# A change to a kernel

A Trainium2 kernel in raw Bass. Each change is traced through the code before it is run; then its result is given, and at the end why.

## The inputs

From the reference program:

~~~python
D_MODEL = 1024
BATCH = 1
SEQ = 256
DEPTH = 2
DEC_BATCH = 8
DEC_SEQ = 1
PAST_LEN = 1024
PAGE_SIZE = 128
N_POOL_LAYERS = (DEPTH + 1) // 2
N_NSA_LAYERS = DEPTH // 2
POOL_WINDOWS = (2, 4, 8, 16)
N_POOL_GROUPS = len(POOL_WINDOWS)
POOL_GROUP = D_MODEL // N_POOL_GROUPS
POOL_BUF = max(POOL_WINDOWS) - 1
N_HEADS = 16
HEAD_DIM = D_MODEL // N_HEADS
N_KV_HEADS = 4
GQA = N_HEADS // N_KV_HEADS
CMP_BLOCK = 32
SLC_BLOCK = 64
SLC_TOPK = 16
WINDOW = 512
Q_BLOCK = 64
N_BRANCH = 3
KV_W = N_KV_HEADS * HEAD_DIM
Q_W = N_HEADS * HEAD_DIM
NSA_IN_COLS = Q_W + 6 * KV_W + N_BRANCH * N_HEADS
FORCE_BONUS = 1000.0
D_FF = 3584
N_EXPERTS = 8
TOP_K = 2
EPS = 1e-6
NEG = -1e30
kernel_name = 'pool_nsa_hybrid_decode_step'
_drawn_inputs = setup_inputs
def setup_inputs(seed: int = 0) -> dict:
    key = jax.random.key(seed)
    k = jax.random.split(key, 24)
    f32 = jnp.float32
    n_pages = PAST_LEN // PAGE_SIZE
    n_used = DEC_BATCH * n_pages
    n_phys = n_used + n_used // 4
    win_buf = min(WINDOW, PAST_LEN)
    def nrm(kk, shape, s):
        return jax.random.normal(kk, shape, f32) * s
    page_table = jax.random.permutation(k[5], n_phys)[:n_used].astype(jnp.int32).reshape(DEC_BATCH, n_pages)
    return {
        'x_prompt': nrm(k[0], (BATCH, SEQ, D_MODEL), 1.0),
        'x_sample': nrm(k[1], (DEC_BATCH, DEC_SEQ, D_MODEL), 1.0),
        'state_pool': nrm(k[2], (N_POOL_LAYERS, DEC_BATCH, POOL_BUF, D_MODEL), 1.0),
        'cache_kv': nrm(k[3], (N_NSA_LAYERS, n_phys, PAGE_SIZE, 4, N_KV_HEADS, HEAD_DIM), 1.0),
        'state_win': nrm(k[4], (N_NSA_LAYERS, DEC_BATCH, win_buf, 2, N_KV_HEADS, HEAD_DIM), 1.0),
        'page_table': page_table,
        'norm_mix': 1.0 + nrm(k[6], (DEPTH, D_MODEL), 0.05),
        'w_pool': nrm(k[7], (N_POOL_LAYERS, N_POOL_GROUPS, POOL_GROUP, POOL_GROUP), POOL_GROUP ** -0.5),
        'pool_scale': 0.5 + nrm(k[8], (N_POOL_LAYERS, D_MODEL), 0.05),
        'w_nsa_in': nrm(k[9], (N_NSA_LAYERS, D_MODEL, NSA_IN_COLS), D_MODEL ** -0.5),
        'w_cmp_k': (1.0 + nrm(k[10], (N_NSA_LAYERS, CMP_BLOCK, N_KV_HEADS), 0.1)) / CMP_BLOCK,
        'w_cmp_v': (1.0 + nrm(k[11], (N_NSA_LAYERS, CMP_BLOCK, N_KV_HEADS), 0.1)) / CMP_BLOCK,
        'w_nsa_out': nrm(k[12], (N_NSA_LAYERS, Q_W, D_MODEL), Q_W ** -0.5),
        'norm_ffn': 1.0 + nrm(k[13], (DEPTH, D_MODEL), 0.05),
        'w_ffn_gate': nrm(k[14], (N_POOL_LAYERS, D_MODEL, D_FF), D_MODEL ** -0.5),
        'w_ffn_up': nrm(k[15], (N_POOL_LAYERS, D_MODEL, D_FF), D_MODEL ** -0.5),
        'w_ffn_down': nrm(k[16], (N_POOL_LAYERS, D_FF, D_MODEL), D_FF ** -0.5),
        'w_router': nrm(k[17], (N_NSA_LAYERS, D_MODEL, N_EXPERTS), D_MODEL ** -0.5),
        'w_moe_gate': nrm(k[18], (N_NSA_LAYERS, N_EXPERTS, D_MODEL, D_FF), D_MODEL ** -0.5),
        'w_moe_up': nrm(k[19], (N_NSA_LAYERS, N_EXPERTS, D_MODEL, D_FF), D_MODEL ** -0.5),
        'w_moe_down': nrm(k[20], (N_NSA_LAYERS, N_EXPERTS, D_FF, D_MODEL), D_FF ** -0.5),
        'norm_final': 1.0 + nrm(k[21], (D_MODEL,), 0.05),
    }
def setup_inputs(seed=0):
    import zlib
    import numpy as np
    out = dict(_drawn_inputs(seed))
    spreads = {}
    factors = {'w_cmp_k': 8.0, 'w_cmp_v': 6.163}
    for name, (base, spread) in spreads.items():
        noise = np.random.default_rng([zlib.crc32(name.encode()), seed]).standard_normal(out[name].shape)
        drawn = base * np.exp(spread * noise) if base else spread * noise
        out[name] = __import__('jax').numpy.asarray(drawn.astype(out[name].dtype))
    for name, factor in factors.items():
        out[name] = (out[name] * factor).astype(out[name].dtype)
    return out
~~~

## The kernel

This version passes the check below. Parts that the changes do not touch are left out, as marked.

~~~python
from contextlib import ExitStack
import numpy as np
import concourse.bass as bass
from concourse import mybir
F32 = mybir.dt.float32
I32 = mybir.dt.int32
ALU = mybir.AluOpType
ACT = mybir.ActivationFunctionType
AX = mybir.AxisListType.X
P = 128
D = 1024
NC = D // P
TP = 256
TS = 8
T = TP + TS
# ... lines 16 to 19 left out
NH, NKV, GQA, HD = 16, 4, 4, 64
KVW = NKV * HD
QW = NH * HD
PAST = 1024
PAGE = 128
NPAGE = PAST // PAGE
CMP = 32
NCMP_P = TP // CMP
NCMP_D = PAST // CMP
# ... lines 29 to 35 left out
FG = 512
NG = DFF // FG
FS = FG // P
NSLOT = 7
TILE = NC * FG
# ... lines 41 to 43 left out
EXPERT_TILES = 3 * NG
USES_BEFORE = 4
SLOPES = np.exp2(-8.0 * np.arange(1, NH + 1, dtype=np.float32) / NH).astype(np.float32)
def constants():
# ... lines 48 to 64 left out
    kp, g, k2 = np.arange(2)[:, None, None], np.arange(4)[None, :, None], np.arange(2)[None, None, :]
# ... lines 66 to 85 left out
def const_columns():
    at, cols = 0, {}
# ... lines 88 to 91 left out
class Steps:
    def __init__(self, eng, sem):
        self.eng, self.sem, self.n, self.per, self.it = eng, sem, 0, 0, None
    def __call__(self, ins):
        ins.then_inc(self.sem, 1)
        self.n += 1
    def settle(self):
        if self.it is None:
            self.eng.wait_ge(self.sem, self.n)
        else:
            self.eng.wait_ge(self.sem, self.it * self.per + self.n)
# ... lines 103 to 111 left out
def build(nc, x_prompt, x_sample, state_pool, cache_kv, state_win, page_table, norm_mix, w_pool, pool_scale,
# ... lines 113 to 117 left out
    with ctx:
        def sb(name, shape, dt=F32):
            return ctx.enter_context(nc.sbuf_tensor(name, shape, dt))
        def sem(name):
            return ctx.enter_context(nc.semaphore(name))
        mm = nc.tensor.matmul
        tr = nc.tensor.transpose
        Q_SLOT0 = (EXPERT_TILES + 3) % NSLOT
        cols, n_const = const_columns()
        cst = sb("cst", [P, n_const])
        def K(name, rows=P):
            a, n = cols[name]
            return cst[0:rows, a:a + n]
        ident = K("ident")
        ones = K("ones")
        ring = sb("ring", [P, NSLOT, TILE])
        xT = sb("xT", [P, NC, T])
        hT = sb("hT", [P, NC, T])
# ... lines 136 to 140 left out
        rms = sb("rms", [P, T])
# ... lines 142 to 149 left out
        banks = ctx.enter_context(nc.psum_tensor("banks", [P, 8, 512], F32))
        def carve(base, *sizes):
            out, at = [], 0
            for n in sizes:
                out.append(base[:, at:at + n])
                at += n
            assert at <= base.shape[1], (at, base.shape)
            return out
        early = ring[:, 5:7, :].rearrange("p s n -> p (s n)")
        x_nat_f, xs_nat, st_nat, wpool_f, stT_f = carve(early, 2 * D, D, D, 2 * D, NC * TS * POOL_BUF)
# ... lines 160 to 162 left out
        sq_f, s2_f, s4_f, s8_f, s16_f, pl_f, pool_out, edge_f, ssum_f = carve(
            arena[:, :], NC * T, 8 * TP, 6 * TP, 4 * TP, 2 * TP, NC * T, D, 30, 16)
        sq = sq_f.rearrange("p (c t) -> p c t", c=NC)
        s2, s4, s8, s16 = (a.rearrange("p (c t) -> p c t", t=TP) for a in (s2_f, s4_f, s8_f, s16_f))
        pl = pl_f.rearrange("p (c t) -> p c t", c=NC)
        ssum = ssum_f.rearrange("p (c b) -> p c b", c=2)
        _, hid_f, sg_f = carve(arena[:, :], NC * T, 2 * FS * T, 2 * T)
# ... lines 170 to 178 stand in the diff
        zkv = zkv_f.rearrange("p (c t) -> p c t", c=12)
        KC_, VC_, KS_, VS_, KW_, VW_ = range(6)
        qT = qT_f.rearrange("p (a g t) -> p a g t", a=2, g=GQA)
        qz = qz_f.rearrange("p (a b m) -> p a b m", a=2, b=TS)
        qa = qa_f.rearrange("p (a m) -> p a m", a=2)
        kcz = kcz_f.rearrange("p (a k n) -> p a k n", a=2, k=2)
        kvn = kvn_f.rearrange("p (j n) -> p j n", j=2)
        gn = gn_f.rearrange("p (j n) -> p j n", j=3)
        pcp = pcp_f.rearrange("p (i h n) -> p i h n", i=2, h=NH)
        kcp = kcp_f.rearrange("p (a n) -> p a n", a=2)
        vcp = vcp_f.rearrange("p (a n) -> p a n", a=2)
        vcz = vcz_f.rearrange("p (m n) -> p m n", m=8)
        gd = gd_f.rearrange("p (r h) -> p r h", r=3)
        pn = pn_f.rearrange("p (r b) -> p r b", r=2)
# ... lines 193 to 205 stand in the diff
        PsT_f, PwT_f, PcT, PnT_f = carve(qz_f, 1024, 512, 128, 256)
        PsT = PsT_f.rearrange("p (c m) -> p c m", c=8)
        PwT = PwT_f.rearrange("p (c m) -> p c m", c=4)
        PnT = PnT_f.rearrange("p (r m) -> p r m", r=2)
        (_, xn_f, xe_f, mh_f, msg, ynat, Pm_f, Gm_f, GT, lg_f, l2_f, eq_f, oh1_f, oh2_f, sel_f, gate_f,
         posx_f, gx_f, one, ovr, items_f, yout_f) = carve(
            arena[:, :], NC * T, NTC * D, NC * CAP, 2 * FS * CAP, FS * CAP, D, T, T, T, 24, 24, 24, 24, 24,
# ... lines 213 to 219 left out
        posx, gx = (a.rearrange("p (j r e) -> p j r e", j=NTC, r=3) for a in (posx_f, gx_f))
        posc, gxc = (a.rearrange("p (j c) -> p j c", j=NTC) for a in (posx_f, gx_f))
        yout = yout_f.rearrange("p (j d) -> p j d", j=3)
        items = sb("items", [1, MAXI + 1], I32)
        n_items = sb("n_items", [1, 1], I32)
        eps = sb("eps", [P, 1])
        consts_in, vecs_in, xin, xsin, states_in, wpool_in, router_in, wgates_in, wcmp_in, pages_in = (
# ... lines 227 to 233 stand in the diff
                             "wb_ready"))
        sq_ready, ms_ready, rms_ready, h_ready = (sem(n) for n in ("sq_ready", "ms_ready", "rms_ready", "h_ready"))
        po_ps, po_sb, pooled, mixed, pool_added = (sem(n) for n in ("po_ps", "po_sb", "pooled", "mixed", "pool_added"))
        gu_ps, silu_done, hid_done, down_ps, ffn_added = (sem(n) for n in (
            "gu_ps", "silu_done", "hid_done", "down_ps", "ffn_added"))
        proj_ps, proj_act, proj_dve, nat_ps, nat_act, nat_dve, gates_ps, gate_e, gates_ready = (sem(n) for n in (
            "proj_ps", "proj_act", "proj_dve", "nat_ps", "nat_act", "nat_dve", "gates_ps", "gate_e", "gates_ready"))
        qz_zero, qz_ready, cp_ready, vcp_ps, vcp_sb, rep_ps, vcz_ready, cs_ps, cs_in, cs_exp, cs_w, pcT_ps, pcT_sb = (
            sem(n) for n in ("qz_zero", "qz_ready", "cp_ready", "vcp_ps", "vcp_sb", "rep_ps", "vcz_ready", "cs_ps",
                             "cs_in", "cs_exp", "cs_w", "pcT_ps", "pcT_sb"))
        kt_ps, kt_act, kt_dve, sc_done, comp_ps, kc_sb, kc_used = (sem(n) for n in (
            "kt_ps", "kt_act", "kt_dve", "sc_done", "comp_ps", "kc_sb", "kc_used"))
        dec_read, dec_max, dec_exp, imp_in, imp_ps, gd_ps, dprob = (sem(n) for n in (
            "dec_read", "dec_max", "dec_exp", "imp_in", "imp_ps", "gd_ps", "dprob"))
        ps_ps, ps_in, ps_max, ps_exp, pw_ready, pt_ps, pt_sb, pv_done, o_sb = (sem(n) for n in (
            "ps_ps", "ps_in", "ps_max", "ps_exp", "pw_ready", "pt_ps", "pt_sb", "pv_done", "o_sb"))
        vcn_ps, vcn_sb, pdt_ps, pdt_sb, od_ps, od_sb, wo_ps, wo_added = (sem(n) for n in (
            "vcn_ps", "vcn_sb", "pdt_ps", "pdt_sb", "od_ps", "od_sb", "wo_ps", "wo_added"))
        xn_ps, xn_act, xn_dve, lg_ps, top_gap, top_exp, sel_ready, pos_ps, table_ready = (sem(n) for n in (
            "xn_ps", "xn_act", "xn_dve", "lg_ps", "top_gap", "top_exp", "sel_ready", "pos_ps", "table_ready"))
        P_ready, G_ready, xe_ps, xe_sb, mgu_ps, msilu, mhid, mdn_ps = (sem(n) for n in (
            "P_ready", "G_ready", "xe_ps", "xe_sb", "mgu_ps", "msilu", "mhid", "mdn_ps"))
        gt_ps, gt_sb, yn_sb, so_ps, so_added, yt_ps, yt_act, yt_dve, y_stored = (sem(n) for n in (
            "gt_ps", "gt_sb", "yn_sb", "so_ps", "so_added", "yt_ps", "yt_act", "yt_dve",
            "y_stored"))
        od_nat, odt_ps = sem("od_nat"), sem("odt_ps")
        ident_in = sem("ident_in")
        dve_steps, eps_ready, wq_ready = sem("dve_steps"), sem("eps_ready"), sem("wq_ready")
# ... lines 262 to 267 left out
        def slot_view(s, shape):
            if shape == "up":
                return ring[:, s, :].rearrange("p (c f) -> p c f", c=NC)
            return ring[:, s, :].rearrange("p (q n) -> p q n", q=FS)
        def extra(s):
            return 16 if s in (O_TILE0 % NSLOT, (O_TILE0 + 1) % NSLOT) else 0
        def wait_tile(eng, t):
            eng.wait_ge(tile_in[t % NSLOT], 16 * (t // NSLOT + 1) + (16 if t >= O_TILE0 else 0))
        def wait_expert_tile(eng, i, j):
            s, u = j % NSLOT, j // NSLOT
            eng.wait_ge(tile_in[s], i * (16 * 3) + (16 * (USES_BEFORE + u + 1) + extra(s)))
        def ffn_tile(wg, wu, wd, j):
            g, kind = divmod(j, 3)
            if kind < 2:
# ... lines 282 to 289 stand in the diff
        @block.sync
        def _(sp):
            sp.dma_start(cst[:, 0:2 * P], consts[:, 0:2 * P]).then_inc(ident_in, 16)
            sp.dma_start(x_nat, x_prompt[0].rearrange("(j p) d -> p j d", p=P)).then_inc(xin, 16)
            sp.dma_start(xs_nat[0:TS, :], x_sample.rearrange("b q d -> (b q) d")).then_inc(xsin, 16)
            for n, v in enumerate((norm_mix[0], norm_mix[1], norm_ffn[0], norm_ffn[1], norm_final, pool_scale[0])):
# ... lines 296 to 300 left out
            for t in range(EXPERT_TILES + 5):
# ... lines 302 to 304 left out
                else:
                    g, kind = divmod(t - NSLOT, 3)
# ... lines 307 to 313 left out
                elif t < Q_TILE0:
                    c0 = QW + (t - KV_TILE0) * FG
                    src, shape = w_in_v[:, :, c0:c0 + FG], "up"
                else:
                    c0 = (t - Q_TILE0) * FG
# ... lines 319 to 324 left out
                if t == 8:
                    sp.dma_start(new_win_sample[0, :, 0:WIN - 1].rearrange("b w s k d -> b (w s k d)"),
                                 state_win[0, :, 1:WIN].rearrange("b w s k d -> b (w s k d)")).then_inc(rows_moved, 16)
            for n in range(2):
                t = O_TILE0 + n
                g, kind = divmod(t - NSLOT, 3)
                sp.wait_ge(down_ps if kind == 2 else gu_ps, (NC if kind == 2 else FS) * (g + 1))
                for k2 in range(2):
                    r0 = (2 * n + k2) * GQA * HD
                    sp.dma_start(slot_view(t % NSLOT, "down")[HD * k2:HD * (k2 + 1)],
                                 w_nsa_out[0, r0:r0 + GQA * HD].rearrange("(g d) n -> d g n", d=HD)
                                 ).then_inc(tile_in[t % NSLOT], 16)
            sp.wait_ge(proj_ps, 12)
            sp.wait_ge(pages_in, 16)
            def load_pages(b, half, dst, c0, c1, done):
                for n in range(4):
                    at = b * NPAGE + half * 4 + n
                    pid = sp.value_load(pages[0:1, at:at + 1], min_val=0, max_val=cache_kv.shape[1] - 1)
                    src = cache_kv[0, bass.ds(pid, 1)].rearrange("o t s k d -> (o t) (s k d)")
                    sp.dma_start(dst[:, n], src[:, c0:c1]).then_inc(done, 16)
            def expert_tile(i, j, weights):
                s = j % NSLOT
                if j >= NSLOT or not isinstance(i, int):
                    g, kind = divmod(j - NSLOT if j >= NSLOT else j + 2 * NSLOT, 3)
                    back = 0 if j >= NSLOT else NG
                    sp.wait_ge(mgu_ps if kind < 2 else mdn_ps, i * NG + (g + 1 - back))
                src, shape = ffn_tile(*weights, j)
                sp.dma_start(slot_view(s, shape), src).then_inc(tile_in[s], 16)
            first = [w[0, 0] for w in (w_moe_gate, w_moe_up, w_moe_down)]
            for b in range(TS):
                for half in range(2):
                    n = 2 * b + half
                    if n >= 3:
                        sp.wait_ge(comp_ps, n - 2)
                    load_pages(b, half, kbuf[n % 3].rearrange("p (n c) -> p n c", n=4), 0, 3 * KVW, kb_in[n % 3])
# ... lines 360 to 381 stand in the diff
            sp.wait_ge(wo_ps, NC)
            for j in range(5, EXPERT_TILES):
                expert_tile(0, j, first)
            def dyn(w, e):
                return w[0, bass.ds(e, 1)].rearrange("o a b -> (o a) b")
            with sp.Fori(1, NE) as i:
                for j in range(EXPERT_TILES):
                    expert_tile(i, j, [dyn(w, i) for w in (w_moe_gate, w_moe_up, w_moe_down)])
# ... lines 390 to 408 left out
        def _(gp):
# ... lines 410 to 422 left out
            gp.memset(qa_f, 0.0).then_inc(qz_zero, 1)
            gp.memset(kcz_f, 0.0).then_inc(qz_zero, 1)
            gp.wait_ge(nat_act, 5)
            gp.wait_ge(nat_dve, 4)
            for j in range(2):
                rows = slice(j * P, (j + 1) * P)
# ... lines 429 to 437 left out
        def _(pe):
# ... lines 439 to 451 left out
            for c in range(NC):
                for j in range(2):
                    tr(banks[:, c, j * P:(j + 1) * P], x_nat[:, j, c * P:(c + 1) * P], ident)
                tr(banks[:, c, TP:T], xs_nat[0:TS, c * P:(c + 1) * P], ident[0:TS, 0:TS]).then_inc(xt_ps, 1)
            pe.wait_ge(vecs_in, 6 * 16)
            pe.wait_ge(xt_dve, 3)
            tr(banks[:, 2, 0:48], vec_rows[:, :], ident[0:48, 0:48]).then_inc(vec_ps, 1)
# ... lines 459 to 533 left out
            for n in range(N_PROJ):
# ... lines 535 to 538 left out
                if n == N_PROJ - 1:
                    pe.wait_ge(wgates_in, 16)
                    w, rows = w_gates[:, :, :], 48
                else:
# ... lines 543 to 545 left out
                    w, rows = slot_view(t % NSLOT, "up"), P
                for c in range(NC):
# ... lines 548 to 553 left out
                    else:
                        at = c * FG + (n - 12) % GQA * P
# ... lines 556 to 564 left out
            for w in range(9):
                j, quad = divmod(w, 3)
                rows = P if j < 2 else TS
# ... lines 568 to 577 left out
            for j in range(3):
                rows = P if j < 2 else TS
# ... lines 580 to 592 left out
            def key_unit(n):
                b, u = divmod(n, 6)
                if u < 4:
                    hf, a = divmod(u, 2)
                    m = 2 * b + hf
                    if a == 0:
                        pe.wait_ge(kb_in[m % 3], 64 * (m // 3 + 1))
# ... lines 600 to 610 left out
            def prompt_compressed(quarter):
# ... lines 612 to 614 left out
                for g in range(2 * (quarter % 2), 2 * (quarter % 2) + 2):
                    for i in range(2):
                        at = ((a * GQA + g) * 2 + i) * 2 * NCMP_P
# ... lines 618 to 621 left out
            def unit_scores(n):
# ... lines 623 to 627 left out
                mm(banks[:, bank, :], qz[:, a, b], KT[:, n % 2], start=(b == 0 and a == 0),
                   stop=(b == TS - 1 and a == 1), skip_group_check=True).then_inc(sc_done, 1)
            def compress_half(m, s):
# ... lines 631 to 636 left out
                for pg in range(4):
                    for a in range(2):
                        at = ((s * NPAGE + 4 * hf + pg) * 2 + a) * 8
                        last = mm(banks[:, 6 + b % 2, at:at + 8], v[:, pg, s * KVW + P * a:s * KVW + P * (a + 1)],
                                  wb[:, s, 2 * a:2 * a + 2, :], start=True, stop=True)
                if s == 1:
                    last.then_inc(comp_ps, 1)
# ... lines 644 to 666 left out
            for i in range(2):
                last = tr(banks[:, 7, P * i:P * (i + 1)], pcp_f[:, P * i:P * (i + 1)], ident)
            last.then_inc(pcT_ps, 1)
            pe.wait_ge(gates_ready, 1)
            mm(banks[:, 6, 64:112], K("spread_b", TS), gn[0:TS, 2, :], start=True, stop=True).then_inc(gd_ps, 1)
            pe.wait_ge(dec_read, 1)
            for b in range(TS):
                for a in range(2):
                    n = 2 * b + a
                    last = tr(banks[0:NCMP_D, n // 4, (n % 4) * P:(n % 4 + 1) * P], vcT[:, b, a], ident)
                if b % 2:
# ... lines 678 to 749 stand in the diff
                    for c in range(8):
                        last = tr(banks[:, c // 4, (c % 4) * P:(c % 4 + 1) * P], sc_s[:, c * P:(c + 1) * P], ident)
                        if c % 4 == 3:
                            last.then_inc(pdt_ps, 1)
                    for c in range(4):
                        last = tr(banks[:, 2, c * P:(c + 1) * P], sc_w[:, c * P:(c + 1) * P], ident)
                    last.then_inc(pdt_ps, 1)
                    tr(banks[0:NCMP_D, 3, 0:P], sc_c, ident)
                    for r in range(2):
# ... lines 759 to 772 stand in the diff
            pe.wait_ge(o_sb, 8)
            for c in range(NC):
                if c >= 4:
                    pe.wait_ge(wo_added, c - 3)
                for m in range(8):
                    a, g = divmod(m, GQA)
                    last = mm(banks[:, 4 + c % 4, 0:T],
                              slot_view((O_TILE0 + a) % NSLOT, "down")[:, g, c * P:(c + 1) * P], hT[:, m],
# ... lines 781 to 821 left out
            def expert_step(i, g):
# ... lines 823 to 830 left out
                for kind in range(2):
                    wait_expert_tile(pe, i, 3 * g + kind)
# ... lines 833 to 876 left out
            for w in (0, 2, 4, 1, 3, 5):
                j, hf = divmod(w, 2)
                rows = P if j < 2 else TS
# ... lines 880 to 885 left out
        def _(act):
            fn = nc.scalar.activation
            def norm(k, added=None, base=0):
                for c in range(NC):
# ... lines 890 to 893 left out
                    fn(sq[:, c], xT[:, c], ACT.Square).then_inc(sq_ready, 1)
                act.wait_ge(ms_ready, k + 1)
                fn(rms[:, :], banks[:, 0, 0:T], ACT.Sqrt, bias=eps[:, 0:1], scale=1.0 / D).then_inc(rms_ready, 1)
            for c in range(1, NC, 2):
                act.wait_ge(xt_ps, c + 1)
                nc.scalar.copy(xT[:, c], banks[:, c, 0:T]).then_inc(xt_act, 1)
            act.wait_ge(eps_ready, 1)
            norm(0)
            for hf in range(2):
                act.wait_ge(st_ps, hf + 1)
                nc.scalar.copy(stT_f[:, 480 * hf:480 * (hf + 1)], banks[:, 1 + 2 * hf, 0:480]).then_inc(st_sb, 1)
# ... lines 905 to 909 left out
            for u in range(FS * NG):
# ... lines 911 to 913 left out
                fn(sg[:, u % 2], banks[:, u % 2, 0:T], ACT.Silu).then_inc(silu_done, 1)
            norm(2, ffn_added, NC * (NG - 1))
            for n in range(0, N_PROJ, 2):
                act.wait_ge(proj_ps, n + 1)
                if n < 12:
                    nc.scalar.copy(zkv[:, n], banks[:, n % 4, 0:T]).then_inc(proj_act, 1)
                elif n < 20:
                    nc.scalar.mul(qT[:, (n - 12) // GQA, (n - 12) % GQA], banks[:, n % 4, 0:T], SCALE).then_inc(proj_act, 1)
                else:
                    nc.scalar.copy(gz[0:48, :], banks[0:48, n % 4, 0:T]).then_inc(proj_act, 1)
            for w in range(0, 9, 2):
# ... lines 925 to 927 left out
                nc.scalar.copy(dst, banks[0:(P if j < 2 else TS), 4 + w % 4, :]).then_inc(nat_act, 1)
            act.wait_ge(gates_ps, 1)
            fn(gn[:, 0:2], banks[:, 5, 0:96].rearrange("p (j n) -> p j n", j=2), ACT.Exp, scale=-1.0)
            fn(gn[0:TS, 2], banks[0:TS, 5, 96:144], ACT.Exp, scale=-1.0).then_inc(gate_e, 1)
            for n in range(0, UNITS, 2):
# ... lines 933 to 935 left out
                nc.scalar.copy(KT[:, n % 2], banks[:, 4 + n % 2, :]).then_inc(kt_act, 1)
                if n == 18:
                    act.wait_ge(cs_in, 1)
                    fn(pcp_f, pcp_f, ACT.Exp).then_inc(cs_exp, 1)
            act.wait_ge(pcT_ps, 1)
            nc.scalar.copy(pcT, banks[:, 7, 0:TP]).then_inc(pcT_sb, 1)
            act.wait_ge(dec_max, 1)
            fn(sc_c, sc_c, ACT.Exp, bias=sm[:, 0:1], accum_out=sm[:, 3:4]).then_inc(dec_exp, 1)
            for q in range(4):
                act.wait_ge(vcn_ps, q + 1)
                nc.scalar.copy(vcn[0:NCMP_D, 2 * q:2 * q + 2].rearrange("p b n -> p (b n)"),
                               banks[0:NCMP_D, q, :]).then_inc(vcn_sb, 1)
            act.wait_ge(dec_max, 2)
            fn(sc_s, sc_s, ACT.Exp, bias=sm[:, 1:2], accum_out=sm[:, 4:5])
            fn(sc_w, sc_w, ACT.Exp, bias=sm[:, 2:3], accum_out=sm[:, 5:6]).then_inc(dec_exp, 1)
            for q, dst in enumerate((PsT_f[:, 0:512], PsT_f[:, 512:1024], PwT_f)):
                act.wait_ge(pdt_ps, q + 1)
                nc.scalar.copy(dst, banks[:, q, :]).then_inc(pdt_sb, 1)
# ... lines 954 to 980 stand in the diff
                nc.scalar.copy(xn[0:CAP, w // 2, 0:512], banks[0:CAP, w, :]).then_inc(xn_act, 1)
            act.wait_ge(top_gap, 1)
            fn(one[0:CAP, 6:9], one[0:CAP, 6:9], ACT.Exp).then_inc(top_exp, 1)
            def xe_copies():
                for hf in range(2):
                    nc.scalar.copy(xe[:, 4 * hf:4 * hf + 4].rearrange("p c s -> p (c s)"),
# ... lines 987 to 991 left out
            with act.Fori(0, count) as i:
                for g in range(NG):
# ... lines 994 to 996 left out
                    fn(msg, banks[:, g % 2, 0:FS * CAP], ACT.Silu).then_inc(msilu, 1)
                act.wait_ge(mdn_ps, i * NG + NG)
                for hf in range(2):
                    nc.scalar.copy(ynat[0:CAP, 512 * hf:512 * (hf + 1)], banks[0:CAP, 4 + hf, :]).then_inc(yn_sb, 1)
# ... lines 1001 to 1003 left out
            for w in range(0, 6, 2):
                act.wait_ge(yt_ps, w // 2 + 1)
                rows = P if w < 4 else TS
                nc.scalar.copy(yout[0:rows, w // 2, 0:512], banks[0:rows, w, :]).then_inc(yt_act, 1)
        @block.vector
        def _(dve):
            V = nc.vector
            tt, ts, stt, red = V.tensor_tensor, V.tensor_scalar, V.scalar_tensor_tensor, V.tensor_reduce
            step = Steps(dve, dve_steps)
            def norm(k, v):
# ... lines 1014 to 1016 left out
                for c in range(NC):
                    stt(hT[:, c], xT[:, c], vecT[:, v, c:c + 1], rstd[:, :], ALU.mult, ALU.mult).then_inc(h_ready, 1)
            V.memset(eps[:, :], EPS).then_inc(eps_ready, 1)
            for c in range(0, NC, 2):
                dve.wait_ge(xt_ps, c + 1)
                V.tensor_copy(xT[:, c], banks[:, c, 0:T]).then_inc(xt_dve, 1)
            dve.wait_ge(vec_ps, 1)
            V.tensor_copy(vecT[:, :, :].rearrange("p v c -> p (v c)"), banks[:, 2, 0:48]).then_inc(vec_sb, 1)
# ... lines 1025 to 1037 left out
            for g, (s, w) in enumerate(zip((s2, s4[:, 0:2], s8[:, 0:2], s16), POOL_WINDOWS)):
# ... lines 1039 to 1048 left out
                stt(pl[:, cs, TP:T], ssum, 1.0 / w, hT[:, cs, TP:T], ALU.mult, ALU.subtract).then_inc(pooled, 1)
# ... lines 1050 to 1064 left out
            for g in range(NG + 1):
                if g == 1:
                    dve.wait_ge(wkT_ps, 1)
                    V.tensor_copy(wkT[:, :, :, :].rearrange("p a s c -> p (a s c)"), banks[:, 4, 0:128]).then_inc(wkT_sb, 1)
# ... lines 1069 to 1090 left out
            def compress_prompt():
                dve.wait_ge(proj_act, 2)
                dve.wait_ge(proj_dve, 2)
                for s, kind in enumerate((KC_, VC_)):
                    for a in range(2):
                        at = (2 * s + a) * TP
# ... lines 1097 to 1102 left out
                for k2 in range(2):
                    half = slice(HD * k2, HD * (k2 + 1))
# ... lines 1105 to 1107 left out
            for n in range(1, N_PROJ, 2):
# ... lines 1109 to 1113 left out
                if n < 12:
                    V.tensor_copy(zkv[:, n], banks[:, n % 4, 0:T]).then_inc(proj_dve, 1)
# ... lines 1116 to 1119 left out
            V.tensor_copy(vcn_p[0:NCMP_P, :], banks[0:NCMP_P, 7, 0:KVW]).then_inc(vcp_sb, 1)
            for w in range(1, 9, 2):
# ... lines 1122 to 1124 left out
                V.tensor_copy(dst, banks[0:(P if j < 2 else TS), 4 + w % 4, :]).then_inc(nat_dve, 1)
# ... lines 1126 to 1128 left out
            for a in range(2):
                for k2 in range(2):
                    at = qz0 + a * TS * P + (2 * a + k2) * GQA
# ... lines 1132 to 1142 left out
            V.reciprocal(gn[0:TS, 2], gn[0:TS, 2]).then_inc(gates_ready, 1)
            pc3 = pcp_f.rearrange("p (x n) -> p x n", n=NCMP_P)
            def compressed_softmax():
# ... lines 1146 to 1155 left out
                tt(pc3, pc3, bc(spread[:, 0:32], 2, NCMP_P), ALU.subtract).then_inc(cs_in, 1)
# ... lines 1157 to 1163 left out
            def compressed_weights():
# ... lines 1165 to 1177 left out
                tt(pc3, pc3, bc(spread[:, 0:32], 2, NCMP_P), ALU.mult).then_inc(cs_w, 1)
            for n in range(1, UNITS, 2):
# ... lines 1180 to 1182 left out
                V.tensor_copy(KT[:, n % 2], banks[:, 4 + n % 2, :]).then_inc(kt_dve, 1)
# ... lines 1184 to 1187 left out
                if n % 6 == 5:
                    b = n // 6
                    dve.wait_ge(comp_ps, 2 * b + 2)
                    if b >= 2:
                        dve.wait_ge(kc_used, b - 1)
                    for s in range(2):
                        at = s * 128
                        v = banks[:, 6 + b % 2, at:at + 128].rearrange("p (n a k q) -> p a n k q", n=NPAGE, a=2, k=2)
                        dst = (kcT[:, b % 2] if s == 0 else vcT[:, b]).rearrange("p a (n q) -> p a n q", n=NPAGE)
                        for k2 in range(2):
                            half = slice(HD * k2, HD * (k2 + 1))
                            last = V.tensor_copy(dst[half], v[half, :, :, k2, :])
                    last.then_inc(kc_sb, 1)
                if n == 17:
                    compressed_softmax()
# ... lines 1203 to 1209 stand in the diff
                width = P * (i + 1)
                dve.wait_ge(ps_ps, n + 1)
                if n >= 4:
                    dve.wait_ge(pt_ps, n - 3)
                stt(PR[:, n % 4, :, 0:width], bc(K("dist_p")[:, TP - width:TP], 1, 2), float(SLOPES[hd]),
                    banks[:, 4 + n % 2, :].rearrange("p (r t) -> p r t", r=2)[:, :, 0:width], ALU.mult, ALU.add
                    ).then_inc(ps_in, 1)
                dve.wait_ge(ps_in, n + 1)
                red(pst[:, n % 4, NEG_MAX], PR[:, n % 4, :, 0:width], AX, ALU.max, negate=True).then_inc(ps_max, 1)
# ... lines 1219 to 1232 left out
            stt(sc_c, K("dist_c"), slope, banks[:, 3, 32:32 + NCMP_D], ALU.mult, ALU.add).then_inc(dec_read, 1)
# ... lines 1234 to 1246 left out
            red(sm16[:, 0:NSLC_D], sc_c.rearrange("p (j r) -> p j r", r=SLC // CMP), AX, ALU.add).then_inc(imp_in, 1)
# ... lines 1248 to 1262 left out
            red(sm[:, 2:3], sc_w, AX, ALU.max, negate=True).then_inc(dec_max, 1)
# ... lines 1264 to 1275 left out
            ts(pn[:, 1, :], K("is_b"), sc_w[:, WIN:WIN + 1], None, ALU.mult).then_inc(dprob, 1)
            def prompt_weights(n):
                hd, i = head(n)
                width = P * (i + 1)
                o = n % 4
                dve.wait_ge(ps_exp, n + 1)
                step(V.reciprocal(pst[:, o, INV_SUM], pst[:, o, SUM]))
                step.settle()
                step(tt(pst[:, o, WEIGHT], pst[:, o, INV_SUM],
                        gn[:, i, NH:3 * NH].rearrange("p (r h) -> p r h", r=2)[:, :, hd], ALU.mult))
# ... lines 1286 to 1309 stand in the diff
            dve.wait_ge(wo_added, NC)
            norm(3, V_FFN1)
            R = slice(0, CAP)
            top = one[R]
            dve.wait_ge(stored, 16 * 9)
            dve.wait_ge(lg_ps, 1)
            step(V.tensor_copy(lg[R], banks[R, 6, 0:NTC * NE].rearrange("p (j e) -> p j e", j=NTC)))
            step.settle()
            order3 = bc(K("e_order", CAP), 1, NTC)
            for r, (src, oh) in enumerate(((lg, oh1), (l2, oh2))):
# ... lines 1320 to 1336 left out
            V.tensor_copy(sel[R], sel[R]).then_inc(sel_ready, 1)
            for w in range(1, 6, 2):
                dve.wait_ge(xn_ps, w + 1)
                V.tensor_copy(xn[0:CAP, w // 2, 512:1024], banks[0:CAP, w, :]).then_inc(xn_dve, 1)
# ... lines 1341 to 1371 left out
            V.tensor_copy(items[0:1, :], items_f[0:1, 0:MAXI + 1]).then_inc(so_added, NC)
            dve.wait_ge(so_added, NC)
            V.tensor_copy(n_items[0:1, :], ovr[0:1, 49:50]).then_inc(table_ready, 1)
# ... lines 1375 to 1407 left out
            for w in range(1, 6, 2):
                dve.wait_ge(yt_ps, 3 + w // 2 + 1)
                rows = P if w < 4 else TS
# ... lines 1411 to 1433 left out
~~~

## The check

Each version is built for the chip and then run in the instruction-level simulator with its race detector on. The run must end, and the outputs must be finite and agree with the reference within bounds. A version can fail by a data race, a semaphore race, a deadlock, NaN or inf, wrong values, a read of memory that it has not written, or a refusal by the build. The simulator fills memory that was never written with NaN and refuses most reads of bytes that still belong to an earlier tile.

## Change 1, to the kernel above

~~~diff
--- before.py
+++ after.py
@@ -170,9 +170,9 @@
         hid = hid_f.rearrange("p (s f t) -> p s f t", s=2, f=FS)
         sg = sg_f.rearrange("p (s t) -> p s t", s=2)
         (zkv_f, qT_f, qz_f, kvn_f, kvs, sc_s, sc_w, sc_c, gn_f, pcp_f, kcp_f, vcp_f, vcz_f, pcT, sm,
-         sm16, gd_f, gdec, pn_f, spread, qa_f, kcz_f) = carve(
+         sm16, gd_f, gdec, pn_f, spread, qa_f, kcz_f, pst_f) = carve(
             arena[:, :], 12 * T, 8 * T, 2048, 3072, 1536, PAST + 1, WIN + 1, NCMP_D, 3 * 48, 256, 16, 16,
-            1024, 256, 16, 64, 48, 3, 2 * TS, 64, 2 * P, 4 * NCMP_P)
+            1024, 256, 16, 64, 48, 3, 2 * TS, 64, 2 * P, 4 * NCMP_P, 4 * 8)
         wq = [arena[:, 20 * T + 2048:20 * T + 2048 + TILE], ring[:, Q_SLOT0, :]]
         gz = rms
         vcn_p = sc_w[:, 0:KVW]
@@ -193,13 +193,16 @@
         late = ring[:, 0:3, :].rearrange("p s n -> p (s n)")
         kb0, kb1, kb2, kt_f, kw_f, vcT_f, kcT_f = carve(late, 3072, 3072, 3072, 1024, 1024, 512, 128)
         kbuf = [kb0, kb1, kb2]
+        vbuf = [kb1, kb2, kb0, ring[:, Q_SLOT0, 0:3072]]
+        V_SLOT = (1, 2, 0, 3)
         KT = kt_f.rearrange("p (s t) -> p s t", s=2)
         KWn = kw_f.rearrange("p (c n) -> p c n", c=4)
         vcT = vcT_f.rearrange("p (b a n) -> p b a n", b=TS, a=2)
         kcT = kcT_f.rearrange("p (s a n) -> p s a n", s=2, a=2)
-        PR_f, PT_f, pst_f, odn = carve(ring[:, (Q_SLOT0 + 1) % NSLOT, :], 4 * 512, 3 * 512, 4 * 8, KVW)
+        PR_f, PT_f = carve(ring[:, (Q_SLOT0 + 1) % NSLOT, :], 4 * 512, 4 * 512)
+        odn = rms[:, 0:KVW]
         PR = PR_f.rearrange("p (s r t) -> p s r t", s=4, r=2)
-        PT = PT_f.rearrange("p (s t) -> p s t", s=3)
+        PT = PT_f.rearrange("p (s t) -> p s t", s=4)
         pst = pst_f.rearrange("p (s n r) -> p s n r", s=4, n=4)
         NEG_MAX, SUM, INV_SUM, WEIGHT = range(4)
         vcn = late[:, 9216:9216 + 2048].rearrange("p (b n) -> p b n", b=TS)
@@ -227,7 +230,7 @@
             sem(n) for n in ("consts_in", "vecs_in", "xin", "xsin", "states_in", "wpool_in", "router_in", "wgates_in",
                              "wcmp_in", "pages_in"))
         tile_in = [sem(f"tile_in{s}") for s in range(NSLOT)]
-        kb_in = [sem(f"kb_in{i}") for i in range(3)]
+        kb_in = [sem(f"kb_in{i}") for i in range(4)]
         stored, rows_moved, kw_in = sem("stored"), sem("rows_moved"), sem("kw_in")
         xt_ps, xt_act, xt_dve, st_ps, st_sb, vec_ps, vec_sb, wkT_ps, wkT_sb, wb_ready = (
             sem(n) for n in ("xt_ps", "xt_act", "xt_dve", "st_ps", "st_sb", "vec_ps", "vec_sb", "wkT_ps", "wkT_sb",
@@ -282,8 +285,9 @@
                 w = (wg, wu)[kind]
                 return w.rearrange("(c p) f -> p c f", p=P)[:, :, g * FG:(g + 1) * FG], "up"
             return wd.rearrange("(q p) n -> p q n", p=P)[:, g * FS:(g + 1) * FS, :], "down"
-        def kb_value(n):
-            return sum(16 * (4 if m < 2 * TS else 9) for m in range(n % 3, n + 1, 3))
+        K_LOADS = (6, 5, 5, 0)
+        def vb_value(b):
+            return 16 * (4 * K_LOADS[V_SLOT[b % 4]] + 9 * (b // 4 + 1))
         GCOL = QW + 6 * KVW
         w_in_v = w_nsa_in[0].rearrange("(c p) n -> p c n", p=P)
         block = ctx.enter_context(nc.Block())
@@ -360,22 +364,21 @@
                 if b:
                     sp.wait_ge(kt_ps, 6 * b)
                 sp.dma_start(KWn, state_win[0, b, :, 0].rearrange("(c p) k d -> p c (k d)", p=P)).then_inc(kw_in, 16)
-                if b == 2:
+            for b in range(TS):
+                if b < 3:
+                    sp.wait_ge(comp_ps, 2 * TS - 2 + b)
+                elif b == 3:
                     sp.wait_ge(proj_ps, N_PROJ - 1)
-                    expert_tile(0, 3, first)
-            for b in range(TS):
-                n = 2 * TS + b
-                if b < 3:
-                    sp.wait_ge(comp_ps, n - 2)
                 else:
-                    sp.wait_ge(od_ps, b - 2)
+                    sp.wait_ge(od_ps, b - 3)
+                buf, done = vbuf[b % 4], kb_in[V_SLOT[b % 4]]
                 for half in range(2):
-                    load_pages(b, half, kbuf[n % 3][:, half * 1024:(half + 1) * 1024].rearrange("p (n c) -> p n c", n=4),
-                               3 * KVW, 4 * KVW, kb_in[n % 3])
-                sp.dma_start(kbuf[n % 3][:, 2048:3072].rearrange("p (c n) -> p c n", c=4),
-                             state_win[0, b, :, 1].rearrange("(c p) k d -> p c (k d)", p=P)).then_inc(kb_in[n % 3], 16)
+                    load_pages(b, half, buf[:, half * 1024:(half + 1) * 1024].rearrange("p (n c) -> p n c", n=4),
+                               3 * KVW, 4 * KVW, done)
+                sp.dma_start(buf[:, 2048:3072].rearrange("p (c n) -> p c n", c=4),
+                             state_win[0, b, :, 1].rearrange("(c p) k d -> p c (k d)", p=P)).then_inc(done, 16)
             sp.wait_ge(od_ps, TS)
-            for j in range(3):
+            for j in range(4):
                 expert_tile(0, j, first)
             sp.wait_ge(odt_ps, TS)
             expert_tile(0, 4, first)
@@ -678,72 +681,85 @@
                     last.then_inc(vcn_ps, 1)
             pe.wait_ge(imp_in, 1)
             mm(banks[:, 6, 0:NSLC_D], K("same_kv"), sm16[:, 0:NSLC_D], start=True, stop=True).then_inc(imp_ps, 1)
-            def where(n):
-                m, r = divmod(n, 4)
+            def where(pair):
+                m, i = divmod(pair, 2)
                 a, g = divmod(m, GQA)
-                k2, i = divmod(r, 2)
-                return m, a, g, k2, i, slice(HD * k2, HD * (k2 + 1))
-            def prompt_scores(n):
-                m, a, g, k2, i, half = where(n)
-                if n >= 2:
-                    pe.wait_ge(ps_in, n - 1)
+                return m, a, g, i
+            def prompt_scores(pair):
+                m, a, g, i = where(pair)
                 for r, kind in enumerate((KS_, KW_)):
-                    last = mm(banks[:, 4 + n % 2, 256 * r:256 * r + P * (i + 1)], qT[half, a, g, i * P:(i + 1) * P],
-                              zkv[half, 2 * kind + a, 0:P * (i + 1)], start=True, stop=True)
-                last.then_inc(ps_ps, 1)
-            def prompt_transposes(n):
-                i = n % 2
-                pe.wait_ge(pw_ready, n + 1)
-                if n >= 2:
-                    pe.wait_ge(pt_sb, n - 1)
-                for r in range(2):
-                    for t in range(i + 1):
-                        at = (r * (i + 1) + t) * P
-                        last = tr(banks[:, 2 + n % 2, at:at + P], PR[:, n % 4, r, t * P:(t + 1) * P], ident)
-                last.then_inc(pt_ps, 1)
-            def prompt_values(n):
-                m, a, g, k2, i, half = where(n)
-                if n % 4 == 0:
+                    for k2 in range(2):
+                        if pair and r == 0:
+                            pe.wait_ge(ps_in, 2 * pair - 1 + k2)
+                        half = slice(HD * k2, HD * (k2 + 1))
+                        last = mm(banks[:, 4 + k2, 256 * r:256 * r + P * (i + 1)], qT[half, a, g, i * P:(i + 1) * P],
+                                  zkv[half, 2 * kind + a, 0:P * (i + 1)], start=True, stop=True)
+                        if r == 1:
+                            last.then_inc(ps_ps, 1)
+            def prompt_transposes(pair):
+                m, a, g, i = where(pair)
+                for k2 in range(2):
+                    n = 2 * pair + k2
+                    pe.wait_ge(pw_ready, n + 1)
+                    if pair:
+                        pe.wait_ge(pt_sb, n - 1)
+                    for r in range(2):
+                        for t in range(i + 1):
+                            at = (r * (i + 1) + t) * P
+                            last = tr(banks[:, 2 + k2, at:at + P], PR[:, n % 4, r, t * P:(t + 1) * P], ident)
+                    last.then_inc(pt_ps, 1)
+            def prompt_values(pair):
+                m, a, g, i = where(pair)
+                if i == 0:
                     if m >= 2:
                         pe.wait_ge(o_sb, m - 1)
                     mm(banks[:, m % 2, 0:TP], vcz[:, m], pcT, start=True, stop=False, skip_group_check=True)
-                pe.wait_ge(pt_sb, n + 1)
+                pe.wait_ge(pt_sb, 2 * pair + 2)
                 for r, kind in enumerate((VS_, VW_)):
                     for t in range(i + 1):
-                        at = (r * (i + 1) + t) * P
-                        c0 = kind * KVW + (2 * a + k2) * HD
-                        last = mm(banks[half, m % 2, i * P:(i + 1) * P], kvn[:, t, c0:c0 + HD],
-                                  PT[:, n % 3, at:at + P], start=False, stop=(r == 1 and t == i),
-                                  skip_group_check=True)
-                last.then_inc(pv_done, 1)
-            def decode_values(b, quarter):
-                n = 2 * TS + b
-                if quarter == 0:
-                    pe.wait_ge(kb_in[n % 3], kb_value(n))
-                    if b >= 2:
-                        pe.wait_ge(od_sb, b - 1)
-                hs = slice(NH * b, NH * (b + 1))
-                out = banks[0:NH, 6 + b % 2, 0:KVW]
+                        for k2 in range(2):
+                            half = slice(HD * k2, HD * (k2 + 1))
+                            at = (r * (i + 1) + t) * P
+                            c0 = kind * KVW + (2 * a + k2) * HD
+                            last = mm(banks[half, m % 2, i * P:(i + 1) * P], kvn[:, t, c0:c0 + HD],
+                                      PT[:, (2 * pair + k2) % 4, at:at + P], start=False, stop=(r == 1 and t == i),
+                                      skip_group_check=True)
+                            if r == 1 and t == i:
+                                last.then_inc(pv_done, 1)
+            def decode_values(pair, quarter):
+                both = (2 * pair, 2 * pair + 1)
+                for b in both:
+                    if quarter == 0:
+                        pe.wait_ge(kb_in[V_SLOT[b % 4]], vb_value(b))
+                        if pair >= 2:
+                            pe.wait_ge(od_sb, 2 * pair - 2)
+                outs = [banks[32 * (b % 2):32 * (b % 2) + NH, 6 + pair % 2, 0:KVW] for b in both]
+                hs = [slice(NH * b, NH * (b + 1)) for b in both]
                 if quarter == 0:
                     for r, kind in enumerate((VS_, VW_)):
-                        mm(out, PnT[0:TS, r, hs], kvs[0:TS, kind * KVW:(kind + 1) * KVW], start=(r == 0), stop=False)
-                    mm(out, PcT[0:NCMP_D, hs], vcn[0:NCMP_D, b, :], start=False, stop=False)
+                        for x in range(2):
+                            mm(outs[x], PnT[0:TS, r, hs[x]], kvs[0:TS, kind * KVW:(kind + 1) * KVW], start=(r == 0), stop=False)
+                    for x, b in enumerate(both):
+                        mm(outs[x], PcT[0:NCMP_D, hs[x]], vcn[0:NCMP_D, b, :], start=False, stop=False)
                 for c in range(3 * quarter, 3 * quarter + 3):
-                    prob = PsT[:, c, hs] if c < 8 else PwT[:, c - 8, hs]
-                    last = mm(out, prob, kbuf[n % 3][:, c * KVW:(c + 1) * KVW], start=False, stop=(c == 11))
-                if quarter == 3:
-                    last.then_inc(od_ps, 1)
-            def decode_outputs(b):
-                pe.wait_ge(od_nat, b + 1)
-                for a in range(2):
-                    last = tr(banks[:, 6 + b % 2, KVW + NH * a:KVW + NH * (a + 1)], odn[0:NH, P * a:P * (a + 1)],
-                              ident[0:NH, 0:NH])
-                last.then_inc(odt_ps, 1)
+                    for x, b in enumerate(both):
+                        prob = PsT[:, c, hs[x]] if c < 8 else PwT[:, c - 8, hs[x]]
+                        last = mm(outs[x], prob, vbuf[b % 4][:, c * KVW:(c + 1) * KVW], start=False, stop=(c == 11))
+                        if c == 11:
+                            last.then_inc(od_ps, 1)
+            def decode_outputs(pair):
+                for b in (2 * pair, 2 * pair + 1):
+                    rows = slice(32 * (b % 2), 32 * (b % 2) + NH)
+                    pe.wait_ge(od_nat, b + 1)
+                    for a in range(2):
+                        at = KVW + 32 * (b % 2) + NH * a
+                        last = tr(banks[:, 6 + pair % 2, at:at + NH], odn[rows, P * a:P * (a + 1)], ident[rows, rows])
+                    last.then_inc(odt_ps, 1)
             pe.wait_ge(pcT_sb, 1)
-            for n in range(36):
-                if n < 32:
-                    prompt_scores(n)
-                if n == 1:
+            for p in range(18):
+                if p < 16:
+                    prompt_scores(p)
+                if p == 0:
                     keep_clock(7, 7)
                     pe.wait_ge(vcn_sb, 4)
                     pe.wait_ge(dprob, 1)
@@ -759,14 +775,13 @@
                         last = tr(banks[0:TS, 3, P * (r + 1):P * (r + 2)], pn[:, r, :], ident)
                     last.then_inc(pdt_ps, 1)
                     pe.wait_ge(pdt_sb, 5)
-                if 2 <= n < 34:
-                    prompt_transposes(n - 2)
-                if 3 <= n < 35:
-                    prompt_values(n - 3)
-                if 2 <= n < 34:
-                    decode_values((n - 2) // 4, (n - 2) % 4)
-                if n >= 7 and n % 4 == 3:
-                    decode_outputs(n // 4 - 1)
+                if 1 <= p < 17:
+                    decode_values((p - 1) // 4, (p - 1) % 4)
+                    prompt_transposes(p - 1)
+                if p >= 2:
+                    prompt_values(p - 2)
+                if p >= 5 and p % 4 == 1:
+                    decode_outputs(p // 4 - 1)
             for c in range(2):
                 wait_tile(pe, O_TILE0 + c)
             pe.wait_ge(od_sb, TS)
@@ -954,27 +969,29 @@
             act.wait_ge(pdt_ps, 4)
             nc.scalar.copy(PcT[0:NCMP_D, :], banks[0:NCMP_D, 3, 0:P]).then_inc(pdt_sb, 1)
             nc.scalar.copy(PnT_f[0:TS, :], banks[0:TS, 3, P:3 * P]).then_inc(pdt_sb, 1)
-            for n in range(35):
-                if n < 32:
-                    act.wait_ge(ps_max, n + 1)
-                    width = P * (n % 2 + 1)
-                    for r in range(2):
-                        last = fn(PR[:, n % 4, r, 0:width], PR[:, n % 4, r, 0:width], ACT.Exp,
-                                  bias=pst[:, n % 4, NEG_MAX, r:r + 1], accum_out=pst[:, n % 4, SUM, r:r + 1])
-                    last.then_inc(ps_exp, 1)
-                if 2 <= n < 34:
-                    q = n - 2
-                    width = 2 * P * (q % 2 + 1)
-                    act.wait_ge(pt_ps, q + 1)
-                    if q >= 3:
-                        act.wait_ge(pv_done, q - 2)
-                    nc.scalar.copy(PT[:, q % 3, 0:width], banks[:, 2 + q % 2, 0:width]).then_inc(pt_sb, 1)
-                if n >= 6 and n % 4 == 2:
-                    b = n // 4 - 1
-                    act.wait_ge(od_ps, b + 1)
-                    if b:
-                        act.wait_ge(odt_ps, b)
-                    nc.scalar.copy(odn[0:NH, :], banks[0:NH, 6 + b % 2, 0:KVW]).then_inc(od_nat, 1)
+            for p in range(18):
+                if p < 16:
+                    width = P * (p % 2 + 1)
+                    for n in (2 * p, 2 * p + 1):
+                        act.wait_ge(ps_max, n + 1)
+                        for r in range(2):
+                            last = fn(PR[:, n % 4, r, 0:width], PR[:, n % 4, r, 0:width], ACT.Exp,
+                                      bias=pst[:, n % 4, NEG_MAX, r:r + 1], accum_out=pst[:, n % 4, SUM, r:r + 1])
+                        last.then_inc(ps_exp, 1)
+                if 1 <= p < 17:
+                    width = 2 * P * ((p - 1) % 2 + 1)
+                    for q in (2 * p - 2, 2 * p - 1):
+                        act.wait_ge(pt_ps, q + 1)
+                        if q >= 4:
+                            act.wait_ge(pv_done, q - 3)
+                        nc.scalar.copy(PT[:, q % 4, 0:width], banks[:, 2 + q % 2, 0:width]).then_inc(pt_sb, 1)
+                if p >= 4 and p % 4 == 0:
+                    for b in (p // 2 - 2, p // 2 - 1):
+                        rows = slice(32 * (b % 2), 32 * (b % 2) + NH)
+                        act.wait_ge(od_ps, b + 1)
+                        if b >= 2:
+                            act.wait_ge(odt_ps, b - 1)
+                        nc.scalar.copy(odn[rows, :], banks[rows, 6 + (b // 2) % 2, 0:KVW]).then_inc(od_nat, 1)
             norm(3, wo_added)
             for w in range(0, 6, 2):
                 act.wait_ge(xn_ps, w + 1)
@@ -1203,7 +1220,7 @@
             def head(n):
                 m, r = divmod(n, 4)
                 a, g = divmod(m, GQA)
-                k2, i = divmod(r, 2)
+                i, k2 = divmod(r, 2)
                 return (2 * a + k2) * GQA + g, i
             def prompt_max(n):
                 hd, i = head(n)
@@ -1286,24 +1303,27 @@
                 step.settle()
                 tt(PR[:, o, :, 0:width], PR[:, o, :, 0:width], bc(pst[:, o, WEIGHT], 2, width), ALU.mult
                    ).then_inc(pw_ready, 1)
-            for n in range(37):
-                if 2 <= n < 32:
-                    prompt_max(n)
-                if 1 <= n < 33:
-                    prompt_weights(n - 1)
-                if n >= 7 and (n - 7) % 4 == 0:
-                    m = (n - 7) // 4
+            for p in range(18):
+                if 1 <= p < 16:
+                    prompt_max(2 * p)
+                    prompt_max(2 * p + 1)
+                if p < 16:
+                    prompt_weights(2 * p)
+                    prompt_weights(2 * p + 1)
+                if p >= 3 and p % 2 == 1:
+                    m = (p - 3) // 2
                     dve.wait_ge(pv_done, 4 * m + 4)
                     V.tensor_copy(hT[:, m, 0:TP], banks[:, m % 2, 0:TP]).then_inc(o_sb, 1)
-                if n >= 8 and n % 4 == 0:
-                    b = n // 4 - 2
-                    dve.wait_ge(odt_ps, b + 1)
-                    for k2 in range(2):
-                        half = slice(HD * k2, HD * (k2 + 1))
-                        v = banks[half, 6 + b % 2, KVW:KVW + 48].rearrange("p (a x) -> p a x", a=2)
-                        last = V.tensor_copy(hT[half, :, TP + b].rearrange("p (a g) -> p a g", a=2),
-                                             v[:, :, GQA * k2:GQA * (k2 + 1)])
-                    last.then_inc(od_sb, 1)
+                if p >= 5 and p % 4 == 1:
+                    for b in (p // 2 - 2, p // 2 - 1):
+                        dve.wait_ge(odt_ps, b + 1)
+                        for k2 in range(2):
+                            half = slice(HD * k2, HD * (k2 + 1))
+                            at = KVW + 32 * (b % 2)
+                            v = banks[half, 6 + (b // 2) % 2, at:at + 48].rearrange("p (a x) -> p a x", a=2)
+                            last = V.tensor_copy(hT[half, :, TP + b].rearrange("p (a g) -> p a g", a=2),
+                                                 v[:, :, GQA * k2:GQA * (k2 + 1)])
+                        last.then_inc(od_sb, 1)
             for c in range(NC):
                 dve.wait_ge(wo_ps, c + 1)
                 tt(xT[:, c], banks[:, 4 + c % 4, 0:T], xT[:, c], ALU.add).then_inc(wo_added, 1)
~~~

### Trace

1. Hunks in order.
- Arena carve: `pst_f` (32 floats) appended.
- `vbuf = [kb1, kb2, kb0, ring[:, Q_SLOT0, 0:3072]]`, `V_SLOT`; `PT` gets 4 slots; `odn` moves to `rms[:, 0:KVW]`.
- `kb_in` grows to 4 semaphores.
- `vb_value`, `K_LOADS` replace `kb_value`.
- SP: V loads into four buffers, with waits on `comp_ps`, `proj_ps`, `od_ps`; expert tile 3 moves behind `od_ps` 8.
- PE helpers work by pair: scores in bank `4 + k2`, transposes in bank `2 + k2`, decode outputs of two batches in bank `6 + pair % 2` at partitions 0:16 and 32:48.
- PE loop: 18 trips.
- ACT loop: 18 trips, `odn[rows]` copies.
- `head`: `i, k2` swapped.
- DVE loop: 18 trips, reads at `KVW + 32 * (b % 2)`.

2. Space. `PR` 2048 + `PT` 2048 = 4096 = `TILE` (8 × 512), so the `carve` assert holds. The arena carve grows from 15717 to 15749 floats; the arena's size is in left-out lines. `pst` is written by `red(pst[..., NEG_MAX])`, `accum_out`, `V.reciprocal` and `tt` before each read.

3. `vb_value`. K loads m = 0..15 by `m % 3` number 6, 5, 5, matching `K_LOADS`. b=0: `kb1`, 16·(20+9) = 464. b=2: `kb0`, 16·(24+9) = 528. b=3: 144. b=4: 608. b=7: 288. Each V load is 8 page DMAs plus one, 9 × 16. The next load on a semaphore is issued only after `od_ps`, which follows PE's wait, so no later DMA can fill the count.

4. SP overwrite guards. b=0 writes `kb1`, last K user m=13, `comp_ps` 14; b=1 `kb2`, m=14, 15; b=2 `kb0`, m=15, 16. b=3 writes slot `Q_SLOT0` = 24 % 7 = 3, which is `wq[1]`, behind `sp.wait_ge(proj_ps, N_PROJ - 1)`, the wait that left with the removed expert load and reappears here. b=4 reuses b=0's buffer at `od_ps` 1, raised on b=0's `c == 11` matmul; b=7 waits 4, b=3's last read. Expert tile 3 follows `od_ps` 8 and still adds 16 to `tile_in[3]`.

5. Index mapping. n = 2·pair + k2 and pair = 2m + i give n = 4m + 2i + k2, which `i, k2 = divmod(r, 2)` inverts. ACT's width `P * (p % 2 + 1)` uses i = pair % 2. `ps_ps` rises on k2=0, then k2=1, at r=1, so `ps_ps` n+1 names bank `4 + n % 2`.

6. Prompt banks. Scores of pair 1 wait `ps_in` 1 before bank 4 and 2 before bank 5: the DVE reads of n=0 and n=1. The row tiles at 0 and 64 write different banks. Transposes wait `pt_sb` n−1, the copy of n−2 out of the same bank; pair 0 follows `pdt_sb` 5. `PT[:, q % 4]` is rewritten after `pv_done` q−3, the increment of reader q−4. DVE evacuates bank m % 2 at `pv_done` 4m+4 = 4, ..., 32; PE restarts it at `o_sb` m−1.

7. Can the loops stall? PE p=0 raises `ps_ps` to 2 before waiting `dprob`; the calls `prompt_max(0)` and `(1)` are in left-out lines. PE p=4: `decode_values(0, 3)` raises `od_ps` to 2. ACT p=4 needs `ps_max` 10 (DVE p=4, needing `pt_ps` 6 from PE p=3), then `pt_ps` 8, then `od_ps` 2. PE p=5 needs `pw_ready` 10, `pt_sb` 8, `od_nat` 2, all from trip 4. PE p=9 needs `od_sb` 2 from DVE p=5. Last: ACT p=16 copies b=6, 7; PE p=17 runs `prompt_values(15)`, `decode_outputs(3)`; DVE p=17 waits `pv_done` 32, `odt_ps` 8. Apart from `kb_in`, which SP's loads raise, every wait is met by a line ahead of the loops, an earlier trip or an earlier line of the same trip.

8. `odn` in `rms`. `gz = rms` was consumed before `gates_ps`, which ACT awaited. Rows for b ≥ 2 are rewritten at `odt_ps` b−1, the transposes of b−2. `norm(3)` rewrites `rms` after `ms_ready` from PE, later in matmul order. Operands `odn[32:48]` and `ident[32:48, 32:48]` share start partition 32, a legal tile position.

9. Accumulation in the shared bank. `outs[0]` starts in quadrant 0, `outs[1]` in quadrant 1. The Trainium skill, PSUM — Partial Sum Buffer, states that a first matmul clears bits only on the quadrants it writes, so both sums survive. ACT's read of b=0 (quadrant 0, `od_ps` 1) may overlap b=1's last matmul (quadrant 1): different quadrants, permitted.

10. Is bank 6 exclusive while `decode_outputs(0)` runs? For b=0 PE does `pe.wait_ge(od_nat, b + 1)` = 1, then `tr(banks[:, 6 + pair % 2, at:at + NH], ...)`, writing all 128 partitions, columns 256:288. ACT's next instruction, b=1, is `nc.scalar.copy(odn[rows, :], banks[rows, 6 + (b // 2) % 2, 0:KVW])`, reading partitions 32:48 of bank 6 after `od_ps` 2 only (`if b >= 2` is false). PE's other waits in p=5 are `pt_sb` 8 and `pw_ready` 10, which come from ACT instructions before both `odn` copies. Nothing orders the ACT read in quadrant 1 with the PE write covering quadrant 1. The same PSUM page states that two engines on one bank × quadrant collide even at disjoint columns. Before the change the bank held one batch, and `od_nat` b+1 covered its ACT read.

11. The DVE side. b=0 waits `odt_ps` 1 and reads bank 6, columns 256:264 and 280:288 (48 split as 2 × 24, heads 4·k2 and 8+4·k2), partitions 0:64 and 64:128. PE's b=1 transposes write columns 288:320 of bank 6 on all partitions, gated by `od_nat` 2 alone, with no wait on `od_sb`. This is a second unordered pair on the same bank and quadrants; the column arithmetic itself is right.

12. PE against itself. b=0 transposes use the row tile at 0, b=1 the row tile at 32, into one bank, with no wait on `odt_ps` between them. The Trainium skill, TensorE: Matmul & The Clock Gate, says matmuls in distinct row groups run concurrently, and the PSUM page forbids two row tiles in one bank at once. With `od_nat` already 2 they issue back to back: a third conflict. Steps 10 to 12 repeat for pairs 1, 2, 3 in banks 7, 6, 7.

13. Weighing. Counts, DMA guards, indices and liveness close. Bank 6 in trip p=5 carries three unordered pairs: first the ACT read of b=1 against b=0's transposes, then the two row tiles, then the DVE read against b=1's transposes. The bytes are disjoint in each pair, so a detector working on addresses alone would let the run pass; the missing order holds on every schedule. The forecast is a PSUM bank conflict reported as a data race at `decode_outputs(0)`.

Verdict before the run: it fails with a data race (chance of passing: 27 in 100).

### Result

The version failed with a data race.

~~~text
PsumBankConflict: PSUM bank conflict (core 0): PE WRITE(banks) and the earlier Activation READ(banks) both use PSUM bank 6, partitions 32-63, and nothing orders them: the earlier instruction is Activation instruction #149 and engine PE is only synchronized with Activation instructions through #148.
Prior Instruction I-6107 : ACT TensorCopy wait:S[od_ps]>=2 out=[dt.float32@rms_set+8448:[[264, 16], [1, 256]]] in=[dt.float32@banks_set+134144:[[4096, 16], [1, 256]]]  update:S[od_nat]++1
Current Instruction I-4499 :  PE Matmult wait:S[od_nat]>=1 out=[dt.float32@banks_set+3328:[[4096, 128], [1, 16]]] in=[dt.float32@cst_set:[[2805, 16], [1, 16]], dt.float32@rms_set:[[264, 16], [1, 128]]] start_tensor_calc=True stop_tensor_calc=True is_transpose=True tile_size=(32, 128) tile_position=(0, 0) 
~~~

## Trying a fix

Step 10 found this: Activation's I-6107, the b=1 copy reading bank 6 partitions 32-63, is #149. PE's I-4499, the b=0 transpose, waits `od_nat` 1 and knows only through #148. Steps 11 and 12 name the pair's other two missing orders, also mended here.

~~~diff
--- before.py
+++ after.py
@@ -749,7 +749,9 @@
                             last.then_inc(od_ps, 1)
             def decode_outputs(pair):
+                pe.wait_ge(od_nat, 2 * pair + 2)
                 for b in (2 * pair, 2 * pair + 1):
                     rows = slice(32 * (b % 2), 32 * (b % 2) + NH)
-                    pe.wait_ge(od_nat, b + 1)
+                    if b % 2:
+                        pe.wait_ge(odt_ps, b)
                     for a in range(2):
                         at = KVW + 32 * (b % 2) + NH * a
@@ -1317,5 +1319,5 @@
                 if p >= 5 and p % 4 == 1:
                     for b in (p // 2 - 2, p // 2 - 1):
-                        dve.wait_ge(odt_ps, b + 1)
+                        dve.wait_ge(odt_ps, 2 * (b // 2) + 2)
                         for k2 in range(2):
                             half = slice(HD * k2, HD * (k2 + 1))
~~~

`od_nat` 2·pair+2 covers both copies, `odt_ps` b separates the row tiles, and DVE reads only after both batches' transposes. The bank is next written behind `od_sb`. ACT raises both `od_nat` counts without waiting for this pair's transposes, so no cycle appears. No space or total changes. What remains is a fault hidden behind this one, perhaps in the left-out arena layout or in the reuse of `rms`; a pass is likelier. Chance of passing: 83 in 100.

The patched version passed the check.

The run confirms that the edits together let the version pass; it was not run on a chip. The patch cures the fault: each wait orders a pair that steps 10 to 12 left open. No changed line was tested alone, so the run does not show that the `odt_ps` waits were needed for the check. Given up within a pair are the overlap of b=0's transposes with ACT's second copy, of the two batches' transposes with each other, and of DVE's first reads with b=1's transposes.

## Why change 1 failed

The rule comes from the Trainium skill, PSUM — Partial Sum Buffer: two engines must not use one bank × quadrant unordered, even at disjoint columns. Before the change the same wait, `od_nat` b+1, was enough, because bank `6 + b % 2` held one batch and that count covered its ACT read.

By that page a chip would be harmed too: an overlap in time raises `PSUM_COLLISION` and can corrupt the read (not run).

The trace in hindsight. Step 10 decided it and named the reported pair. One clause there is false: "PE's other waits in p=5 are `pt_sb` 8 and `pw_ready` 10, which come from ACT instructions". DVE raises `pw_ready`, behind `ps_exp` 10 from ACT. PE also waits on `ps_in` 10 and on `kb_in`. None of these follows ACT's copy for b=1, so the conclusion stands.

The result settles step 13's doubt: the detector reports a PSUM conflict by bank and quadrant, even where the bytes are disjoint. The conflicts of steps 11 and 12 were never reported; the patched version orders them together with the first, so no run shows the check's answer to either. Step 2 (arena size), step 7 (`prompt_max(0)` and `(1)`) and step 8 (readers of `gz`) rested on left-out lines.

To carry over. When two items are packed into one PSUM bank at different quadrants, check every later write to that bank whose partitions reach more than its own item's quadrant. It must be ordered with every other engine's access in each quadrant that it writes, whichever item that access belongs to. Writes from different row tiles of one tiling mode into one quadrant of that bank need an order too.
